# A change to a kernel

A Trainium2 kernel in raw Bass. Each change is traced through the code before it is run; then its result is given, and at the end why.

## The inputs

From the reference program:

~~~python
D_MODEL = 1024
BATCH = 1
SEQ = 512
DEPTH = 1
CHUNK = 64
N_META = 16
PAD = CHUNK - N_META
A_KDIM = 128
A_HEADS = D_MODEL // A_KDIM
A_FDIM = A_HEADS * A_KDIM
A_WIDTH = D_MODEL // 2
A_VDIM = A_WIDTH // A_HEADS
POOL_WINDOWS = (2, 4, 8, 16)
B_GROUPS = 4
B_WIDTH = D_MODEL // 2
B_GDIM = B_WIDTH // B_GROUPS
N_BRANCH = 2
SPLITS = (A_FDIM, 2 * A_FDIM, 2 * A_FDIM + A_WIDTH, 2 * A_FDIM + 2 * A_WIDTH,
          2 * A_FDIM + 2 * A_WIDTH + B_WIDTH, 2 * A_FDIM + 2 * A_WIDTH + B_WIDTH + D_MODEL)
IN_COLS = 2 * A_FDIM + 2 * A_WIDTH + B_WIDTH + N_BRANCH * D_MODEL
D_FF = ((8 * D_MODEL // 3 + 127) // 128) * 128
CONV_W = 3
EPS = 1e-6
DEPTH_2 = 2
HEAD_DIM = 64
N_Q_HEADS = 12
N_KV_HEADS_A = 4
N_MEM_HEADS = 4
N_MEM = 256
MIX_WIDTH = (N_Q_HEADS + N_MEM_HEADS) * HEAD_DIM
W_IN_A = (N_Q_HEADS + 2 * N_KV_HEADS_A + N_MEM_HEADS) * HEAD_DIM
W_IN_B = (3 * N_Q_HEADS + N_MEM_HEADS) * HEAD_DIM
WINDOW = 128
BLOCK = 128
GRID_W = 64
NA_ROWS_MAX = 8
NA_COLS = 16
def setup_inputs(seed=0):
    out = dict(first_inputs(seed))
    for name, value in second_inputs(seed + 1).items():
        if name != "x":
            out[name + "_2"] = value
    return out
def setup_inputs(seed=0):
    import zlib
    import numpy as np
    out = dict(_drawn_inputs(seed))
    spreads = {}
    factors = {'b_f': 8.0,
     'head_norm_g': 2.733,
     'conv_b': 8.0,
     'norm_mix_2': 6.479,
     'norm_ffn_2': 2.726,
     'norm_mem_2': 8.0,
     'norm_final_2': 2.875,
     'sink_a_2': 4.831}
    for name, (base, spread) in spreads.items():
        noise = np.random.default_rng([zlib.crc32(name.encode()), seed]).standard_normal(out[name].shape)
        drawn = base * np.exp(spread * noise) if base else spread * noise
        out[name] = __import__('jax').numpy.asarray(drawn.astype(out[name].dtype))
    for name, factor in factors.items():
        out[name] = (out[name] * factor).astype(out[name].dtype)
    return out
~~~

## The kernel

This version passes the check below. Parts that the changes do not touch are left out, as marked.

~~~python
from contextlib import ExitStack
import concourse.bass as bass
from concourse import mybir
from concourse.alu_op_type import AluOpType as ALU
ACT = mybir.ActivationFunctionType
AX = mybir.AxisListType
F32 = mybir.dt.float32
F32R = mybir.dt.float32r
U8 = mybir.dt.uint8
P = 128
D = 1024
KD = D // P
SEQ = 512
# ... lines 14 to 16 left out
EPS = 1e-6
# ... lines 18 to 25 left out
FT = DFF // P
FH = FT // 2
HD = 64
QH = 12
KVA = 4
MH = 4
AH = QH + MH
NMEM = 256
# ... lines 34 to 36 left out
SLOT = FH * P
UNIT = KD * P
def columns():
    at, n = {}, 0
# ... lines 41 to 43 left out
        at[name] = n
# ... lines 45 to 48 left out
    at, n = {}, 0
    for name, width in (("ident", P), ("ones", P), ("pair_ones", P), ("restart", T1), ("first_counts", 64),
                        ("eps", 1), ("slopes", QH)):
        at[name] = n
# ... lines 53 to 55 left out
def build(nc, t):
    pc, cc = columns(), constant_columns()
    ctx = ExitStack()
    with ctx:
        def sem(name):
            return ctx.enter_context(nc.semaphore(name))
        fixed = [(nc.sbuf_usable_end - nc.sbuf_bytes_remaining + 31) // 32 * 32]
        def sb(at, name, shape, dt=F32):
# ... lines 64 to 72 left out
        lbc = sb(fixed, "lbc", [P, 5, KD])
        stat = sb(fixed, "stat", [P, 13, 6])
# ... lines 75 to 80 left out
        w_hi = [sb(fixed, f"w_hi{i}", [P, SLOT], F32R) for i in range(2)]
        w_lo = [sb(fixed, f"w_lo{i}", [P, SLOT], F32R) for i in range(2)]
        H = sb(fixed, "H", [P, KD, T1])
        z_hi = sb(fixed, "z_hi", [P, KD, T1], F32R)
        z_lo = sb(fixed, "z_lo", [P, KD, T1], F32R)
        region = fixed[0]
        at = [region]
# ... lines 88 to 95 left out
        at = [first_rows]
# ... lines 97 to 102 left out
        at = [scratch]
        sq = [sb(at, f"sq{i}", [P, T1]) for i in range(2)]
        acc = sb(at, "acc", [P, T1])
        rstd = sb(at, "rstd", [P, T1])
        sig = sb(at, "sig", [P, T1])
# ... lines 108 to 111 left out
        at = [scratch + 5 * 4 * T1]
# ... lines 113 to 115 left out
        at = [region + 2 * HEADS * 4 * T1]
        mix_hi = sb(at, "mix_hi", [P, KD, T1], F32R)
        mix_lo = sb(at, "mix_lo", [P, KD, T1], F32R)
        at = [region]
        g_hi = sb(at, "g_hi", [P, FH, T1], F32R)
        g_lo = sb(at, "g_lo", [P, FH, T1], F32R)
# ... lines 122 to 129 left out
        mz_hi = sb(at, "mz_hi", [P, KD, NMEM], F32R)
        mz_lo = sb(at, "mz_lo", [P, KD, NMEM], F32R)
        ur, vr = cv[0], cv[1]
# ... lines 133 to 135 left out
        at = [scratch + 5 * 4 * T1]
        mk_at = at[0]
        mk = sb(at, "mk", [P, 2 * MH, NMEM])
        mv = sb(at, "mv", [P, 2 * 2, NMEM])
# ... lines 140 to 146 left out
        at = [region]
# ... lines 148 to 155 left out
        att_scale = sig
# ... lines 157 to 162 left out
        at = [fixed[0] - 2 * 4 * KD * T1]
# ... lines 164 to 172 left out
        at = [scratch]
        lf = sb(at, "lf", [P, T1])
        kk = sb(at, "kk", [P, T1])
        A = sb(at, "A", [P, T1])
# ... lines 177 to 189 left out
        B = sb(at, "B", [P, T1])
        ps = [ctx.enter_context(nc.psum_tensor(f"ps{i}", [P, 2, 512], F32)) for i in range(4)]
# ... lines 192 to 196 left out
        ones = con[:, cc["ones"]:cc["ones"] + P]
# ... lines 198 to 200 left out
        def vec(name, i=0):
            return par[:, bass.ds(pc[name] + i, 1)]
# ... lines 203 to 215 left out
        hi_done = sem("hi_done")
        lo_done = sem("lo_done")
        used = sem("used")
        ps_free = [sem(f"ps_free{i}") for i in range(2)]
# ... lines 220 to 237 left out
            def at(self, name, count):
                return self.sems[name], count + self.base[name]
# ... lines 240 to 252 left out
        n2, norm_a0, norm_f0, norm_a1, norm_f1 = rounds("late", late_counts, twice, late_counts,
                                                             {**late_counts, "z": KD}, late_counts)
        norm_a, norm_f = (norm_a0, norm_a1), (norm_f0, norm_f1)
        fin_x = sem("fin_x")
        ffn_counts = {"conv": 6 * FH, "sig": 2 * FH, "si": 2 * FH, "g": 2 * FH, "hi": 2 * FH, "lo": 2 * FH}
        f1, *ffn2 = rounds("ffn", ffn_counts, {**ffn_counts, "conv": 0}, {**ffn_counts, "conv": 0})
# ... lines 259 to 264 stand in the diff
        ATT_START = {"s": 12, "ls": 12, "t": 12, "pa": 1, "pd": 1, "y": 2, "out": 3, "bias": 3}
        atts = rounds("att", att_counts, {**att_counts, "sum": 0, "scaled": 14, "q_hi": 12, "q_lo": 12, "va": 2, "vd": 2}, start=ATT_START)
        last = stage("last", "sq", "acc", "z", "turned", "rows", "add", "sum", "root", "inv", "out_dve", "out_pool", "out_act")
        rpb_loaded = [sem(f"rpb_loaded{i}") for i in range(3)]
# ... lines 269 to 277 stand in the diff
            for half in "ab":
                STREAM += [(f"up{l}_{half}", 2 * FH, UNIT), (f"down{l}_{half}", 8, SLOT)]
        UNITS, WIDTHS = {}, []
        for name, count, width in STREAM:
            UNITS[name] = len(WIDTHS)
            WIDTHS += [width] * count
# ... lines 284 to 290 stand in the diff
            FREED[name] = so_far
            so_far = (so_far[0] + a, so_far[1] + b)
# ... lines 293 to 295 left out
        def psv(tokens, i):
            return ps[i][:, :, 0:HALF] if tokens == T1 else ps[i][:, 0, 0:tokens]
# ... lines 298 to 310 left out
        def first_scale(column, rows=P):
            return stat[0:rows, 5, column:column + 1]
        def turned_memory(k):
# ... lines 314 to 319 stand in the diff
            return (ps[0][:, 0, :], ps[0][:, 1, :], ps[1][:, 0, :])[r][:, 0:4 * HD]
        def v_bank(l, half, c):
# ... lines 322 to 327 left out
        HALF_SEQ, DONE = SEQ // 2, (KD - 1) * P
        def last_bank(m, half=0):
# ... lines 330 to 351 left out
        def h_tile(tokens, k):
            return H[:, k, :] if tokens == T1 else H[:, k, META:]
# ... lines 354 to 365 left out
        def cols(w, c0, kt=KD, k0=0, width=P):
            return w[k0 * P:(k0 + kt) * P, bass.ds(c0, width)].rearrange("(k p) c -> p k c", p=P)
# ... lines 368 to 370 left out
        def _(sp):
# ... lines 372 to 376 left out
            def load(n, s, src, kt=KD, width=P):
                sp.wait_ge(lo_done, n + 1)
                sp.dma_start(raw[s][:, 0:kt * width].rearrange("p (k c) -> p k c", k=kt), src)\
                  .then_inc(w_loaded[s], 16)
# ... lines 381 to 407 left out
            def ffn(tag, w_up, w_down):
                for b, half in enumerate("ab"):
                    if tag == "" and b == 1:
                        sp.wait_ge(used, UNITS["up_a"] + 2)
                        sp.dma_start(mem_rows[:, :, :], t["mem_2"][0].rearrange("(c p) d -> p c d", p=P))\
                          .then_inc(mem_loaded, 16)
                        sp.dma_start(att_con[:, :], t["attention_constants"]).then_inc(att_loaded, 16)
                    with sp.Fori(0, FH) as j:
# ... lines 416 to 433 stand in the diff
                    rows = slice(GRID_R - 1 - rq, 2 * GRID_R - 1 - rq)
                    sp.dma_start(rpb_raw[r][rq * BC:(rq + 1) * BC, :, :],
                                 t["rpb"][bass.ds(h, 1), :, rows, :].rearrange("o c r x -> (o c) r x"))\
                      .then_inc(rpb_loaded[r], 16)
            for l in range(2):
# ... lines 439 to 442 left out
                for i in range(qkw // (2 * P)):
                    if l == 1 and 2 <= i < 5:
                        sp.wait_ge(used, n + 2)
# ... lines 446 to 470 left out
        def _(pool):
# ... lines 472 to 510 left out
            def head(h):
# ... lines 512 to 528 left out
            def ffn_low(s, tokens):
                for b in range(2):
                    def body(j):
                        pool.wait_ge(*s.at("hi", b * FH + j + 1))
                        low(gv[:, 0:tokens], g_hi[:, j, 0:tokens], g_lo[:, j, 0:tokens], s["lo"])
                    with pool.Fori(0, FH) as j:
                        body(j)
# ... lines 536 to 542 stand in the diff
                pool.wait_ge(*s.at("q_lo", (8, 12)[l]))
                def biases(h, g, r):
# ... lines 545 to 577 left out
        def _(act):
            def split_hi(n, s, width=UNIT):
                act.wait_ge(w_loaded[s], (n - s) * 8 + 16)
                act.wait_ge(used, n + 1)
                act.activation(w_hi[s][:, 0:width], raw[s][:, 0:width], ACT.Copy).then_inc(hi_done, 1)
# ... lines 583 to 621 left out
            def late_root(s, tokens):
                n, width = pieces(tokens)
                act.wait_ge(*s.at("inv", 1))
                act.activation(stat[0:width, 1, 0:n], stat[0:width, 0, 0:n], ACT.Sqrt).then_inc(s["root"], 1)
# ... lines 626 to 764 left out
            def residual_squares(name, tokens, sems, g=None, g2=None, order=None):
                n, freed = UNITS[name], FREED[name]
# ... lines 767 to 773 left out
                                act.wait_ge(*sems.at("z_lo", m - 1))
                            act.activation(blocked(z), x, ACT.Identity, scale=g(m)).then_inc(sems["z"], 1)
                            act.wait_ge(*sems.at("z", m + 1))
                            act.activation(hi, z, ACT.Copy).then_inc(sems["z_hi"], 1)
                        elif g:
                            act.activation(hi, x, ACT.Identity, scale=g(m)).then_inc(sems["z_hi"], 1)
                        act.activation(square, x, ACT.Square).then_inc(sems["sq"], 1)
                        if g2:
                            act.activation((ur, vr)[s][:, 0:tokens], x, ACT.Square, scale=g2(m))\
                               .then_inc(sems["sq"], 1)
# ... lines 784 to 802 left out
            def memory_split():
                act.wait_ge(mem_turned, 1)
                for k in range(KD):
                    if k >= 4:
# ... lines 807 to 812 stand in the diff
                    act.wait_ge(last["turned"], m + 1)
                    act.activation(out_rows[:, :, m * P:(m + 1) * P],
                                   last_bank(m).rearrange("p (c f) -> p c f", c=CHUNKS), ACT.Copy)\
                       .then_inc(last["rows"], 1)
                act.preload_act_table_set("sqrt_and_others")
                for m in range(KD - 1):
                    s = m % 2
                    act.wait_ge(ps_free[s], freed[s] + 2 + m // 2)
                    if m >= 2:
                        act.wait_ge(last["acc"], m)
                    act.activation(sq[s][:, 0:SEQ], H[:, m, META:], ACT.Square).then_inc(last["sq"], 1)
# ... lines 824 to 846 left out
            def ffn(tag, tokens, s, norm, own, before=None, between=None, **scales):
                for b, half in enumerate("ab"):
# ... lines 849 to 852 left out
                    def body(j, width, first=False):
# ... lines 854 to 859 left out
                        if tag == "":
                            act.wait_ge(*s.at("conv", 3 * jj + 3))
                            act.activation(sig[:, 0:SEQ], cv[2][:, 0:SEQ], ACT.Sigmoid).then_inc(s["sig"], 1)
                        else:
                            act.wait_ge(ps_free[0], FREED[name][0] + 2 + j)
                            act.activation(sig[:, 0:tokens], ur[:, 0:tokens], ACT.Sigmoid).then_inc(s["sig"], 1)
                        split_hi(n + 2 * j + 3, 1, width)
                        act.wait_ge(*s.at("g", jj + 1))
                        act.activation(g_hi[:, j, 0:tokens], gv[:, 0:tokens], ACT.Copy).then_inc(s["hi"], 1)
# ... lines 869 to 873 left out
                    else:
                        peeled(act, FH, body, UNIT, SLOT)
                    if b and between:
# ... lines 877 to 911 stand in the diff
                def rounded_heads(m):
                    act.wait_ge(*s.at("scaled", m + 1))
# ... lines 914 to 917 left out
                    act.activation(hi, tile, ACT.Copy).then_inc(s["q_hi"], 1)
                for m in range(queries + keys + 2):
# ... lines 920 to 922 left out
                    if m == 0 and l == 1:
                        late_root(norm_a[l], SEQ)
# ... lines 925 to 930 stand in the diff
                    for j in range(2):
                        heads = ps[half][j * HD:(j + 1) * HD, 0:1, :]
# ... lines 933 to 937 left out
                        else:
                            head = 2 * (m - queries - keys) + j
# ... lines 940 to 942 left out
                def values_taken(half, count, width):
                    act.wait_ge(used, n + count * (half + 1) + 2)
# ... lines 945 to 954 left out
                def copy(h, memory, b):
                    _, width = span(memory, b)
# ... lines 957 to 997 left out
        def _(dve):
            def split_lo(n, s, width=UNIT):
                dve.wait_ge(hi_done, n + 1)
                dve.tensor_tensor(w_lo[s][:, 0:width], raw[s][:, 0:width], w_hi[s][:, 0:width].bitcast(F32),
                                  ALU.subtract).then_inc(lo_done, 1)
# ... lines 1003 to 1018 left out
                dve.tensor_tensor(yy, y, y, ALU.mult).then_inc(n1["inv"], 1)
                dve.wait_ge(n1["inv"], done + 3)
                dve.tensor_tensor(f, yy, v, ALU.mult).then_inc(n1["inv"], 1)
                dve.wait_ge(n1["inv"], done + 4)
                dve.tensor_scalar(f, f, -0.5, 1.5, ALU.mult, ALU.add).then_inc(n1["inv"], 1)
                dve.wait_ge(n1["inv"], done + 5)
                dve.tensor_tensor(better, y, f, ALU.mult).then_inc(n1["inv"], 1)
# ... lines 1026 to 1065 left out
                dve.tensor_scalar(v, ps[2][0:width, 0, 0:n], 1.0 / D, EPS, ALU.mult, ALU.add).then_inc(s["inv"], 1)
# ... lines 1067 to 1069 left out
                dve.tensor_tensor(yy, y, y, ALU.mult).then_inc(s["inv"], 1)
                dve.wait_ge(*s.at("inv", 3))
                dve.tensor_tensor(f, yy, v, ALU.mult).then_inc(s["inv"], 1)
                dve.wait_ge(*s.at("inv", 4))
                dve.tensor_scalar(f, f, -0.5, 1.5, ALU.mult, ALU.add).then_inc(s["inv"], 1)
                dve.wait_ge(*s.at("inv", 5))
                dve.tensor_tensor(better, y, f, ALU.mult).then_inc(s["inv"], 1)
                dve.wait_ge(*s.at("wide", 1))
            def late_mean(s, tokens):
                n, width = pieces(tokens)
                dve.wait_ge(*s.at("sum", 1))
                dve.tensor_scalar(stat[0:width, 0, 0:n], ps[2][0:width, 0, 0:n], 1.0 / D, EPS, ALU.mult, ALU.add)\
                   .then_inc(s["inv"], 1)
            def late_inverse(s, tokens, row=0, done=1, roots=1):
                n, width = pieces(tokens)
                v, root, y, yy, f, better = (stat[0:width, row + i, 0:n] for i in range(6))
                dve.wait_ge(*s.at("root", roots))
                dve.reciprocal(y, root).then_inc(s["inv"], 1)
                dve.wait_ge(*s.at("inv", done + 1))
                dve.tensor_tensor(yy, y, y, ALU.mult).then_inc(s["inv"], 1)
                dve.wait_ge(*s.at("inv", done + 2))
                dve.tensor_tensor(f, yy, v, ALU.mult).then_inc(s["inv"], 1)
                dve.wait_ge(*s.at("inv", done + 3))
                dve.tensor_scalar(f, f, -0.5, 1.5, ALU.mult, ALU.add).then_inc(s["inv"], 1)
                dve.wait_ge(*s.at("inv", done + 4))
                dve.tensor_tensor(better, y, f, ALU.mult).then_inc(s["inv"], 1)
# ... lines 1096 to 1104 left out
            def keys(h):
                if h:
                    dve.wait_ge(mx["turn"], 10 * (h - 1) + 2)
                    dve.wait_ge(mx["log_k"], h)
                dve.tensor_scalar(kk[:, :], qf[:, 2 * h + 1, :], lbc[:, 2, h:h + 1], lbc[:, 1, h:h + 1],
                                  ALU.mult, ALU.add).then_inc(mx["k"], 1)
# ... lines 1111 to 1126 left out
            dve.tensor_tensor(lbc[:, 4, :], par[:, pc["final_g"]:pc["final_g"] + KD],
                              par[:, pc["mix_g"]:pc["mix_g"] + KD], ALU.mult).then_inc(lb_step, 1)
# ... lines 1129 to 1293 left out
            def residual(name, tokens, sems, g=None, twice=False, order_in=None, order_out=None):
                n, freed = UNITS[name], FREED[name]
                if sems:
                    dve.memset(acc[:, 0:tokens], 0.0).then_inc(sems["acc"], 1)
                    if twice:
                        dve.memset(sig[:, 0:tokens], 0.0).then_inc(sems["acc"], 1)
                def add(m, s, i):
# ... lines 1301 to 1308 left out
                    dve.wait_ge(*sems.at("sq", done + 1))
                    dve.wait_ge(*sems.at("acc", done + 1 + twice))
                    dve.tensor_tensor(sums[:, 0:tokens], sums[:, 0:tokens], x[:, 0:tokens], ALU.add)\
                       .then_inc(sems["acc"], 1)
# ... lines 1313 to 1319 left out
                            dve.wait_ge(*sems.at("z_hi", m + 1))
                            if order_out:
                                dve.tensor_tensor(lo, (ur, vr)[s][:, 0:tokens], hi, ALU.subtract)\
                                   .then_inc(sems["z_lo"], 1)
                            else:
                                dve.scalar_tensor_tensor(lo, h_tile(tokens, m), g(m), hi, ALU.mult, ALU.subtract)\
                                   .then_inc(sems["z_lo"], 1)
# ... lines 1327 to 1346 left out
            def memory_split():
                for k in range(KD):
# ... lines 1349 to 1354 stand in the diff
                for m in range(KD - 1):
                    s = m % 2
                    dve.wait_ge(used, n + m + 3)
                    dve.tensor_tensor(H[:, m, META:], H[:, m, META:], psv(SEQ, s), ALU.add).then_inc(ps_free[s], 1)
                    dve.wait_ge(last["sq"], m + 1)
                    dve.wait_ge(last["acc"], m + 1)
                    dve.tensor_tensor(acc[:, 0:SEQ], acc[:, 0:SEQ], sq[s][:, 0:SEQ], ALU.add).then_inc(last["acc"], 1)
                    if m < 6:
                        split_lo(n + m + 2, s, SLOT)
                for half in range(2):
                    c, lo = 2 * half, half * HALF_SEQ
                    tile = H[:, KD - 1, META + lo:META + lo + HALF_SEQ]
                    dve.wait_ge(used, n + KD + 2 + half)
                    dve.tensor_tensor(tile, tile, ps[1][:, half, 0:HALF_SEQ], ALU.add).then_inc(last["add"], 1)
                    dve.wait_ge(last["add"], half + 1)
# ... lines 1370 to 1372 left out
                    v, root, y, yy, f, better = (stat[:, i, c:c + 2] for i in range(6))
                    done = 6 * half
                    dve.wait_ge(last["sum"], half + 1)
                    dve.tensor_scalar(v, ps[0][:, 1, c:c + 2], 1.0 / D, EPS, ALU.mult, ALU.add).then_inc(last["inv"], 1)
# ... lines 1377 to 1379 left out
                    dve.tensor_tensor(yy, y, y, ALU.mult).then_inc(last["inv"], 1)
                    dve.wait_ge(last["inv"], done + 3)
                    dve.tensor_tensor(f, yy, v, ALU.mult).then_inc(last["inv"], 1)
                    dve.wait_ge(last["inv"], done + 4)
                    dve.tensor_scalar(f, f, -0.5, 1.5, ALU.mult, ALU.add).then_inc(last["inv"], 1)
                    dve.wait_ge(last["inv"], done + 5)
                    dve.tensor_tensor(better, y, f, ALU.mult).then_inc(last["inv"], 1)
# ... lines 1387 to 1390 left out
            def ffn(tag, tokens, s, norm, own, before=None, between=None, **scales):
                for b, half in enumerate("ab"):
# ... lines 1393 to 1396 left out
                    def body(j, width, first=False):
# ... lines 1398 to 1433 left out
                        dve.wait_ge(ps_free[1], FREED[name][1] + 2 + j)
# ... lines 1435 to 1442 left out
                    else:
                        peeled(dve, FH, body, UNIT, SLOT)
                    if b and between:
# ... lines 1446 to 1490 stand in the diff
                first_key, keys = 6, (2, 6)[l]
                def scaled(m):
                    s_, pair = m % 2, m // 2
                    dve.wait_ge(ps_free[s_], freed[s_] + 2 + pair)
# ... lines 1495 to 1498 left out
                    else:
                        head = 2 * (m - first_key - keys)
# ... lines 1501 to 1503 left out
                def rest_heads(m):
# ... lines 1505 to 1511 left out
                    dve.tensor_tensor(lo, tile, hi.bitcast(F32), ALU.subtract).then_inc(s["q_lo"], 1)
# ... lines 1513 to 1516 left out
                for m in range(2 * pairs):
                    if 1 <= m <= first_key + keys:
                        rest_heads(m - 1)
                    split_lo(n + m + 2, m % 2, WIDTHS[n + m + 2])
# ... lines 1521 to 1526 stand in the diff
                    for c in range(2, 4):
                        x = dve.tensor_scalar(v_tok[:, c, half * width:(half + 1) * width],
# ... lines 1529 to 1548 left out
                def copy(h, memory, b):
                    _, width = span(memory, b)
# ... lines 1551 to 1647 left out
        def _(pe):
            uses = [0, 0]
            def products(s, k, w0, rhs_hi, rhs_lo, outs, first, last):
                rounded(s, k, w0, rhs_hi, rhs_lo, outs, first)
                return rest(s, k, w0, rhs_hi, outs, last)
            def rounded(s, k, w0, rhs_hi, rhs_lo, outs, first):
                for rhs, a in ((rhs_hi, first), (rhs_lo, False)):
                    for out, lo, width in outs:
                        pe.matmul(out, w_hi[s][:, w0 + k * P:w0 + (k + 1) * P], rhs[:, lo:lo + width],
                                  start=a, stop=False)
            def rest(s, k, w0, rhs_hi, outs, last):
                for out, lo, width in outs:
                    x = pe.matmul(out, w_lo[s][:, w0 + k * P:w0 + (k + 1) * P], rhs_hi[:, lo:lo + width],
                                  start=False, stop=last)
                return x
            def outs528(i):
                return [(ps[i][:, b, 0:HALF], b * HALF, HALF) for b in range(2)]
            def gemm(name, tokens, count, hi, lo, kt=KD, tile_ready=None, outs_of=None, after_unit=None, in_unit=None):
                n, freed = UNITS[name], FREED[name]
                def pair(i, tile_ready):
                    for s in range(2):
                        pe.wait_ge(ps_free[s], freed[s] + 1 + i)
                        if outs_of:
                            outs = outs_of(s)
                        else:
                            outs = outs528(s) if tokens == T1 else [(ps[s][:, 0, 0:tokens], 0, tokens)]
                        if tile_ready:
                            pe.wait_ge(lo_done, n + 2 * i + s + 3)
                            for k in range(kt):
                                if s == 0:
                                    tile_ready(k)
                                x = products(s, k, 0, hi[:, k, :], lo[:, k, :], outs, k == 0, k == kt - 1)
                                if in_unit and s == 1 and k == 3:
                                    in_unit()
                        else:
                            pe.wait_ge(hi_done, n + 2 * i + s + 1)
                            for k in range(kt):
                                rounded(s, k, 0, hi[:, k, :], lo[:, k, :], outs, k == 0)
                            pe.wait_ge(lo_done, n + 2 * i + s + 3)
                            for k in range(kt):
                                x = rest(s, k, 0, hi[:, k, :], outs, k == kt - 1)
                        x.then_inc(used, 1)
                        if after_unit and tile_ready and s == 0:
                            after_unit()
                if tile_ready:
                    pair(0, tile_ready)
                    with pe.Fori(0, count - 1) as i:
                        pair(i + 1, None)
                else:
                    with pe.Fori(0, count) as i:
                        pair(i, None)
            def late_tile(s):
                return lambda k: pe.wait_ge(*s.at("z_lo", k + 1))
# ... lines 1701 to 1746 left out
            def norm_spread(s, tokens, row=5, done=6, bank=0):
                n, width = pieces(tokens)
                pe.wait_ge(*s.at("inv", done))
                for c in range(n):
                    b, lo = divmod(c * width, HALF) if tokens == T1 else (bank, c * width)
                    x = pe.matmul(ps[3][:, b, lo:lo + width], stat[0:width, row, c:c + 1].to_broadcast([width, P]),
                                  ident[0:width, 0:width], start=True, stop=True)
                x.then_inc(s["wide"], 1)
# ... lines 1755 to 1932 left out
            x.then_inc(used, 1)
# ... lines 1934 to 1936 left out
            gemm("out", T1, 4, mix_hi, mix_lo, KD, lambda k: pe.wait_ge(brs["lo"], k + 3))
            def ffn(tag, tokens, s, norm, between=None):
                normed = SEQ if tag else T1
                for b, half in enumerate("ab"):
                    if b:
                        gemm(f"up{tag}_{half}", tokens, FH, z_hi, z_lo, KD, None, None if tag else conv_outs)
                    else:
                        gemm(f"up{tag}_{half}", tokens, FH, z_hi, z_lo, KD, late_tile(norm),
                             None if tag else conv_outs, lambda: norm_sum(norm, normed),
# ... lines 1946 to 1952 stand in the diff
                             lambda k: pe.wait_ge(*s.at("lo", 2 + b * FH + k)))
            def last_gemm(tile_ready):
                n, freed = UNITS["down1_b"], FREED["down1_b"]
# ... lines 1956 to 1963 left out
                def sums(half):
                    pe.wait_ge(last["acc"], KD)
                    pe.wait_ge(last["sq"], KD + half)
# ... lines 1967 to 1971 left out
                for m in range(KD - 1):
                    s = m % 2
                    outs = [(ps[s][:, 0, :], 0, SEQ)]
# ... lines 1975 to 1989 left out
                    x.then_inc(used, 1)
                pe.wait_ge(ps_free[1], freed[1] + 4)
                pe.wait_ge(lo_done, n + KD + 2)
                for half in range(2):
                    outs = [(ps[1][:, half, 0:HALF_SEQ], half * HALF_SEQ, HALF_SEQ)]
# ... lines 1995 to 2001 left out
                    for k in range(FH):
                        x = rest(1, k, 0, g_hi[:, k, :], outs, k == FH - 1)
# ... lines 2004 to 2009 stand in the diff
                    for c in range(2):
                        x = pe.transpose(turned_memory(k)[:, c * P:(c + 1) * P], mem_rows[:, c, k * P:(k + 1) * P],
# ... lines 2012 to 2052 stand in the diff
                n, freed, s = UNITS[f"v{l}"], FREED[f"out{l}"], atts[l]
                count, kt, width = ((2, 4, KVA * HD), (4, 2, 384))[l]
                def scores(h, r, n_, b, kv):
                    memory = n_ >= QH
                    _, width = span(memory, b)
                    bank = banks(r + b)[:, 0:width]
# ... lines 2059 to 2094 left out
                def turn(h, r, memory, b):
                    _, width = span(memory, b)
# ... lines 2097 to 2103 left out
                def values(h, r, memory, b, kv, n_):
                    _, width = span(memory, b)
                    if b == 0:
                        pe.wait_ge(*s.at("out", h - 2))
                    pe.wait_ge(*(s.at("pd", h + 1) if b == 3 else s.at("pa", 3 * h + (b + 1))))
                    for j in range(width // P):
                        block = key_block(memory, b, j)
                        if memory:
                            v = mv[:, 2 * l + block, (n_ - QH) * HD:(n_ - QH + 1) * HD]
                        else:
                            v = v_tok[:, block, kv * HD:(kv + 1) * HD]
                        x = pe.matmul(y_bank(r)[:, b * HD:(b + 1) * HD], pts[b % 2][:, j * P:(j + 1) * P], v,
                                      start=j == 0, stop=j == width // P - 1)
                    x.then_inc(s["y"], 1)
# ... lines 2118 to 2226 left out
~~~

## The check

Each version is built for the chip and then run in the instruction-level simulator with its race detector on. The run must end, and the outputs must be finite and agree with the reference within bounds. A version can fail by a data race, a semaphore race, a deadlock, NaN or inf, wrong values, a read of memory that it has not written, or a refusal by the build. The simulator fills memory that was never written with NaN and refuses most reads of bytes that still belong to an earlier tile. The race detector takes semaphore waits and drains, with what follows from them, as order. Queue order serves between TensorE's matmuls and transposes, except in the row-tile case below; on another engine it does not order a compute instruction's write after an earlier compute instruction's read, whatever the distance. It also counts as data races, when nothing orders them, two engines on one PSUM bank and 32-partition quadrant, reads included; two matmuls from different row tiles of one tiling mode into one bank and quadrant; and two Pool instructions in which different Q7 cores both read or both write the same 16 partitions, the cores being counted from each operand's start partition. A wait on an engine's compute instruction covers its earlier compute instructions. Most reads of SBUF or PSUM bytes last written under another tensor's name are refused, padding included.

## Change 1, to the kernel above

~~~diff
--- before.py
+++ after.py
@@ -259,6 +259,7 @@
         masks_ready = sem("masks_ready")
         mem_loaded, mem_step, mem_turned = sem("mem_loaded"), sem("mem_step"), sem("mem_turned")
         mem_hi, mem_lo = sem("mem_hi"), sem("mem_lo")
+        mem_keys, mem_values = sem("mem_keys"), sem("mem_values")
         att_counts = {"zero": 1, "scaled": 10, "q_hi": 8, "q_lo": 8, "va": 1, "vd": 1, "s": 4 * AH, "ls": 4 * AH, "max": 4 * MH, "neg": AH, "exp": 4 * AH, "t": 4 * AH,
                       "pa": 3 * AH, "pd": AH, "y": 4 * AH, "sum": QH, "inv": AH, "out": AH, "bias": QH,
                       "turned": KD, "hi": KD, "lo": KD}
@@ -269,9 +270,11 @@
         att_loaded, out_sent = sem("att_loaded"), sem("out_sent")
         STREAM = [("qf", 16, UNIT), ("v", 4, UNIT), ("pinog", 8, UNIT), ("gates", 16, UNIT), ("branch", 8, UNIT),
                   ("out", 8, UNIT)]
-        for half in "ab":
-            STREAM += [(f"up_{half}", 2 * FH, UNIT), (f"down_{half}", 8, SLOT)]
-        STREAM += [("mem", 8, UNIT)]
+        MERGED = [("down", 0), ("down", 1), ("mem", 0), ("down", 2), ("mem", 1), ("down", 3), ("mem", 2), ("down", 4),
+                  ("mem", 3), ("down", 5), ("mem", 4), ("down", 6), ("down", 7), ("mem", 5), ("mem", 6), ("mem", 7)]
+        STREAM += [("up_a", 2 * FH, UNIT), ("down_a", 8, SLOT), ("up_b", 2 * FH, UNIT)]
+        STREAM += [(("down_b" if u == 0 else f"merged{u}"), 1, SLOT if kind == "down" else UNIT)
+                   for u, (kind, _) in enumerate(MERGED)]
         for l in range(2):
             STREAM += [(f"qk{l}", (10, 14)[l], UNIT), (f"v{l}", (2, 8)[l], (UNIT, 2 * 384)[l]),
                        (f"out{l}", 8, UNIT)]
@@ -284,7 +287,6 @@
         FREED, so_far = {}, (0, 0)
         for name, a, b in ([("qf", 8, 8), ("v", 0, 1), ("pinog", 4, 4), ("gates", 8, 8),
                             ("out", 4, 4)] + [(f"{w}_{h}", c, c) for h in "ab" for w, c in (("up", FH), ("down", 4))]
-                           + [("mem", 4, 2)]
                            + [x for l in range(2) for x in
                               [(f"qk{l}", (5, 7)[l], (5, 7)[l]), (f"out{l}", 4, 4)]
                               + [(f"{w}{l}_{h}", c, c) for h in "ab" for w, c in (("up", FH), ("down", 4))]]):
@@ -314,6 +316,9 @@
             return ps[2 + k % 4 // 2][:, k % 2, k // 4 * NMEM:(k // 4 + 1) * NMEM]
         def ls(r, b):
             return (ls_first[:, b, :], ls_second[b][:, :], ls_third[:, b, :])[r]
+        def memory_bank(m, c=0):
+            i, b = (2, m % 4) if m % 4 < 2 else ((3, 0)[m // 4], c)
+            return ps[i][:, b, 0:NMEM]
         def y_slot(head):
             return chunked(y_heads[:, head // 2 * 2, :], 4)[:, :, head % 2 * HD:(head % 2 + 1) * HD]
         def y_bank(r):
@@ -416,18 +421,26 @@
                         n = UNITS[f"up{tag}_{half}"] + 2 * j
                         load(n, 0, cols(w_up, j * P + b * FH * P))
                         load(n + 1, 1, cols(w_up, j * P + (DFF + b * FH * P)))
+                    if tag == "" and b == 1:
+                        downs_and_memory()
+                        continue
                     with sp.Fori(0, 4) as i:
                         n = UNITS[f"down{tag}_{half}"] + 2 * i
                         load(n, 0, cols(w_down, i * (2 * P), FH, b * FH), FH)
                         load(n + 1, 1, cols(w_down, i * (2 * P) + P, FH, b * FH), FH)
+            def downs_and_memory():
+                w_down = t["w_down"][0]
+                for u, (kind, m) in enumerate(MERGED):
+                    n, s = UNITS["down_b"] + u, (UNITS["down_b"] + u) % 2
+                    if kind == "down":
+                        load(n, s, cols(w_down, m * P, FH, FH), FH)
+                        continue
+                    w = t["w_mem_kv_2"][m // 4]
+                    if m % 4 < 2:
+                        load(n, s, cols(w, m % 4 * P))
+                    else:
+                        load(n, s, cols(w, MH * HD, 4, 4 * (m % 2), MH * HD), 4, MH * HD)
             ffn("", t["w_up"][0], t["w_down"][0])
-            n = UNITS["mem"]
-            for l in range(2):
-                w = t["w_mem_kv_2"][l]
-                for s in range(2):
-                    load(n + 4 * l + s, s, cols(w, s * P))
-                for s in range(2):
-                    load(n + 4 * l + 2 + s, s, cols(w, MH * HD, 4, 4 * s, MH * HD), 4, MH * HD)
             def bias_load(h, r):
                 sp.wait_ge(*atts[1].at("bias", h - 2))
                 for rq in range(GRID_R):
@@ -536,7 +549,7 @@
             ffn_low(f1, SEQ)
             for l in range(2):
                 s = atts[l]
-                pool.wait_ge(used, UNITS[("mem", "qk1")[l]] + 2)
+                pool.wait_ge(used, UNITS[f"qk{l}"] + 2)
                 pool.memset(q_mem[HD:, :, :], 0.0).then_inc(s["zero"], 1)
                 pool.wait_ge(*s.at("zero", 1))
                 pool.wait_ge(att_loaded, 16)
@@ -807,6 +820,33 @@
                         act.wait_ge(mem_lo, k - 3)
                     act.activation(mz_hi[:, k, :], turned_memory(k), ACT.Identity, scale=vec("mem_g", k))\
                        .then_inc(mem_hi, 1)
+            def merged_squares():
+                n, freed, sums = UNITS["down_b"], FREED["down_b"], norm_a0
+                for u, (kind, m) in enumerate(MERGED):
+                    act.wait_ge(used, n + u + 3)
+                    split_hi(n + u + 2, (n + u) % 2, WIDTHS[n + u + 2])
+                    if kind == "down":
+                        i = m % 2
+                        x = h_tile(SEQ, m)
+                        act.wait_ge(ps_free[i], freed[i] + 2 + m // 2)
+                        act.activation(z_hi[:, m, 0:SEQ], x, ACT.Identity, scale=lbc[:, 4, m:m + 1])\
+                           .then_inc(sums["z_hi"], 1)
+                        if m >= 2:
+                            act.wait_ge(*sums.at("acc", 2 * m))
+                        act.activation(sq[i][:, 0:SEQ], x, ACT.Square).then_inc(sums["sq"], 1)
+                        act.activation((ur, vr)[i][:, 0:SEQ], x, ACT.Square, scale=vec("final_g", m))\
+                           .then_inc(sums["sq"], 1)
+                    elif m % 4 < 2:
+                        head = MH * (m // 4) + 2 * (m % 4)
+                        act.activation(mk[:, head, :], memory_bank(m), ACT.Copy)
+                        for j in range(2):
+                            x = act.activation(mk[j * HD:(j + 1) * HD, head + 1, :], memory_bank(m)[HD:, :], ACT.Copy)
+                        x.then_inc(mem_keys, 1)
+                    if m == 5 and kind == "mem":
+                        late_root(sums, SEQ)
+                    elif m == 6 and kind == "mem":
+                        act.wait_ge(*sums.at("inv", 9))
+                        act.activation(stat[:, 7, 0:4], stat[:, 6, 0:4], ACT.Sqrt).then_inc(sums["root"], 1)
             def last_squares():
                 n, freed = UNITS["down1_b"], FREED["down1_b"]
                 def rows(m):
@@ -877,35 +917,12 @@
                         between()
                     if b and not norm:
                         last_squares()
+                    elif b and tag == "":
+                        merged_squares()
                     else:
                         residual_squares(f"down{tag}_{half}", tokens, norm if b else None, **(scales if b else {}))
             ffn("", SEQ, f1, norm_a0, n2, memory_rows, memory_split,
                 g=lambda k: lbc[:, 4, k:k + 1], g2=lambda k: vec("final_g", k))
-            n = UNITS["mem"]
-            def memory_keys(l, t_):
-                act.wait_ge(used, n + 4 * l + t_ + 3)
-                head = MH * l + 2 * t_
-                act.activation(mk[:, head, :], ps[t_][:, 0, 0:NMEM], ACT.Copy)
-                for j in range(2):
-                    x = act.activation(mk[j * HD:(j + 1) * HD, head + 1, :], ps[t_][HD:, 0, 0:NMEM], ACT.Copy)
-                x.then_inc(ps_free[t_], 1)
-            split_hi(n + 2, 0)
-            memory_keys(0, 0)
-            split_hi(n + 3, 1)
-            late_root(norm_a0, SEQ)
-            memory_keys(0, 1)
-            split_hi(n + 4, 0)
-            act.wait_ge(*norm_a0.at("inv", 9))
-            act.activation(stat[:, 7, 0:4], stat[:, 6, 0:4], ACT.Sqrt).then_inc(norm_a0["root"], 1)
-            split_hi(n + 5, 1)
-            memory_keys(1, 0)
-            split_hi(n + 6, 0)
-            memory_keys(1, 1)
-            split_hi(n + 7, 1)
-            act.wait_ge(*norm_a0.at("wide", 2))
-            act.activation(att_scale[:, 0:SEQ], ps[3][:, 1, :], ACT.Copy).then_inc(norm_a0["copied"], 1)
-            split_hi(n + 8, 0)
-            split_hi(n + 9, 1)
             def layer(l):
                 n, freed = UNITS[f"qk{l}"], FREED[f"qk{l}"]
                 queries, keys, s = 6, (2, 6)[l], atts[l]
@@ -925,6 +942,9 @@
                     split_hi(n + m + 2, half, WIDTHS[n + m + 2])
                     if m == 0 and l == 1:
                         late_scale(norm_a[l], SEQ, att_scale)
+                    elif m == 0:
+                        act.wait_ge(*norm_a0.at("wide", 2))
+                        act.activation(att_scale[:, 0:SEQ], ps[3][:, 1, :], ACT.Copy).then_inc(norm_a0["copied"], 1)
                     act.wait_ge(used, n + m + 3)
                     if 2 <= m < queries + keys:
                         act.wait_ge(*s.at("q_lo", m - 1))
@@ -1349,6 +1369,51 @@
                     dve.wait_ge(mem_hi, k + 1)
                     dve.scalar_tensor_tensor(mz_lo[:, k, :], turned_memory(k), vec("mem_g", k),
                                              mz_hi[:, k, :].bitcast(F32), ALU.mult, ALU.subtract).then_inc(mem_lo, 1)
+            def merged_residual():
+                n, freed, s = UNITS["down_b"], FREED["down_b"], norm_a0
+                def chain_one():
+                    late_mean(s, SEQ)
+                    late_inverse(s, SEQ)
+                    dve.wait_ge(*s.at("inv", 6))
+                    dve.tensor_tensor(stat[:, 11, 0:4], stat[:, 5, 0:4], stat[:, 5, 0:4], ALU.mult).then_inc(s["inv"], 1)
+                    dve.wait_ge(*s.at("inv", 7))
+                    dve.tensor_tensor(stat[:, 10, 0:4], stat[:, 11, 0:4], ps[2][:, 0, 4:8], ALU.mult)\
+                       .then_inc(s["inv"], 1)
+                    dve.wait_ge(*s.at("inv", 8))
+                    dve.tensor_scalar(stat[:, 6, 0:4], stat[:, 10, 0:4], 1.0 / D, EPS, ALU.mult, ALU.add)\
+                       .then_inc(s["inv"], 1)
+                def chain_two():
+                    late_inverse(s, SEQ, 6, 9, 2)
+                    dve.wait_ge(*s.at("inv", 14))
+                    dve.tensor_tensor(stat[:, 12, 0:4], stat[:, 11, 0:4], stat[:, 5, 0:4], ALU.mult)\
+                       .then_inc(s["inv"], 1)
+                dve.memset(acc[:, 0:SEQ], 0.0).then_inc(s["acc"], 1)
+                dve.memset(sig[:, 0:SEQ], 0.0).then_inc(s["acc"], 1)
+                for u, (kind, m) in enumerate(MERGED):
+                    i = m % 2
+                    if kind == "down":
+                        dve.wait_ge(used, n + u + 3)
+                        dve.tensor_tensor(h_tile(SEQ, m), h_tile(SEQ, m), psv(SEQ, i), ALU.add).then_inc(ps_free[i], 1)
+                    split_lo(n + u + 2, (n + u) % 2, WIDTHS[n + u + 2])
+                    if kind == "down":
+                        dve.wait_ge(*s.at("z_hi", m + 1))
+                        dve.wait_ge(ps_free[i], freed[i] + 2 + m // 2)
+                        dve.scalar_tensor_tensor(z_lo[:, m, 0:SEQ], h_tile(SEQ, m), lbc[:, 4, m:m + 1],
+                                                 z_hi[:, m, 0:SEQ].bitcast(F32), ALU.mult, ALU.subtract)\
+                           .then_inc(s["z_lo"], 1)
+                        for j, (total, x) in enumerate(((acc, sq[i]), (sig, (ur, vr)[i]))):
+                            dve.wait_ge(*s.at("sq", 2 * m + j + 1))
+                            dve.wait_ge(*s.at("acc", 2 * m + j + 1))
+                            dve.tensor_tensor(total[:, 0:SEQ], total[:, 0:SEQ], x[:, 0:SEQ], ALU.add)\
+                               .then_inc(s["acc"], 1)
+                    elif m % 4 == 3:
+                        dve.wait_ge(used, n + u + 3)
+                        l, bank = m // 4, (3, 0)[m // 4]
+                        dve.tensor_copy(mv[:, 2 * l:2 * l + 2, :], ps[bank][:, :, 0:NMEM]).then_inc(mem_values, 1)
+                    if kind == "mem" and m == 5:
+                        chain_one()
+                    elif kind == "mem" and m == 6:
+                        chain_two()
             def last_residual():
                 n = UNITS["down1_b"]
                 dve.memset(acc[:, 0:SEQ], 0.0).then_inc(last["acc"], 1)
@@ -1446,45 +1511,14 @@
                         between()
                     if b and not norm:
                         last_residual()
+                    elif b and tag == "":
+                        merged_residual()
                     else:
                         residual(f"down{tag}_{half}", tokens, norm if b else None, **(scales if b else {}))
             ffn("", SEQ, f1, norm_a0, n2, memory_rows, memory_split, g=lambda k: lbc[:, 4, k:k + 1], twice=True)
-            n = UNITS["mem"]
-            def memory_values(l):
-                dve.wait_ge(used, n + 4 * l + 6)
-                dve.tensor_copy(mv[:, 2 * l:2 * l + 2, :], ps[0][:, :, 0:NMEM]).then_inc(ps_free[0], 1)
             def final_scaled(k):
                 dve.scalar_tensor_tensor(h_tile(SEQ, k), h_tile(SEQ, k), vec("final_g", k), psv(SEQ, 3),
                                          ALU.mult, ALU.mult).then_inc(fin_x, 1)
-            s = norm_a0
-            split_lo(n + 2, 0)
-            split_lo(n + 3, 1)
-            late_mean(s, SEQ)
-            late_inverse(s, SEQ)
-            dve.wait_ge(*s.at("inv", 6))
-            dve.tensor_tensor(stat[:, 11, 0:4], stat[:, 5, 0:4], stat[:, 5, 0:4], ALU.mult).then_inc(s["inv"], 1)
-            dve.wait_ge(*s.at("inv", 7))
-            dve.tensor_tensor(stat[:, 10, 0:4], stat[:, 11, 0:4], ps[2][:, 0, 4:8], ALU.mult).then_inc(s["inv"], 1)
-            dve.wait_ge(*s.at("inv", 8))
-            dve.tensor_scalar(stat[:, 6, 0:4], stat[:, 10, 0:4], 1.0 / D, EPS, ALU.mult, ALU.add).then_inc(s["inv"], 1)
-            split_lo(n + 4, 0)
-            late_inverse(s, SEQ, 6, 9, 2)
-            dve.wait_ge(*s.at("inv", 14))
-            dve.tensor_tensor(stat[:, 12, 0:4], stat[:, 11, 0:4], stat[:, 5, 0:4], ALU.mult).then_inc(s["inv"], 1)
-            memory_values(0)
-            split_lo(n + 5, 1)
-            dve.wait_ge(*s.at("wide", 1))
-            for k in range(3):
-                final_scaled(k)
-            split_lo(n + 6, 0)
-            for k in range(3, 6):
-                final_scaled(k)
-            split_lo(n + 7, 1)
-            for k in range(6, KD):
-                final_scaled(k)
-            split_lo(n + 8, 0)
-            memory_values(1)
-            split_lo(n + 9, 1)
             def layer(l):
                 s = atts[l]
                 n, freed = UNITS[f"qk{l}"], FREED[f"qk{l}"]
@@ -1521,6 +1555,8 @@
                     if m == 0:
                         dve.wait_ge(*norm_a[l].at("copied", 1))
                     scaled(m)
+                    if l == 0 and m < KD:
+                        final_scaled(m)
                 n = UNITS[f"v{l}"]
                 def values_taken(half, count, width):
                     dve.wait_ge(used, n + count * (half + 1) + 2)
@@ -1946,7 +1982,9 @@
                              lambda: norm_spread(norm, normed))
                     if b and between:
                         between()
-                    if b and tag == "1":
+                    if b and tag == "":
+                        merged_gemm(lambda k: pe.wait_ge(*s.at("lo", 2 + FH + k)))
+                    elif b and tag == "1":
                         last_gemm(lambda k: pe.wait_ge(*s.at("lo", 2 + FH + k)))
                     else:
                         gemm(f"down{tag}_{half}", tokens, 4, g_hi, g_lo, FH,
@@ -2004,6 +2042,66 @@
                     x.then_inc(used, 1)
                 sums(1)
                 turn(KD - 1, 1, 2)
+            def merged_gemm(tile_ready):
+                n, freed = UNITS["down_b"], FREED["down_b"]
+                def down(u, m):
+                    s, i = (n + u) % 2, m % 2
+                    outs = [(ps[i][:, 0, :], 0, SEQ)]
+                    pe.wait_ge(ps_free[i], freed[i] + 1 + m // 2)
+                    if m == 0:
+                        pe.wait_ge(lo_done, n + u + 3)
+                        for k in range(FH):
+                            tile_ready(k)
+                            x = products(s, k, 0, g_hi[:, k, :], g_lo[:, k, :], outs, k == 0, k == FH - 1)
+                        return x
+                    pe.wait_ge(hi_done, n + u + 1)
+                    for k in range(FH):
+                        rounded(s, k, 0, g_hi[:, k, :], g_lo[:, k, :], outs, k == 0)
+                    pe.wait_ge(lo_done, n + u + 3)
+                    for k in range(FH):
+                        x = rest(s, k, 0, g_hi[:, k, :], outs, k == FH - 1)
+                    return x
+                def keys(u, m):
+                    s, outs = (n + u) % 2, [(memory_bank(m), 0, NMEM)]
+                    pe.wait_ge(mem_keys, 2 * (m // 4))
+                    pe.wait_ge(hi_done, n + u + 1)
+                    for k in range(KD):
+                        rounded(s, k, 0, mz_hi[:, k, :], mz_lo[:, k, :], outs, k == 0)
+                    pe.wait_ge(lo_done, n + u + 3)
+                    for k in range(KD):
+                        x = rest(s, k, 0, mz_hi[:, k, :], outs, k == KD - 1)
+                    return x
+                def values(u, m):
+                    s = (n + u) % 2
+                    pe.wait_ge(lo_done, n + u + 3)
+                    if m == 6:
+                        pe.wait_ge(ps_free[0], freed[0] + 5)
+                    for kk_ in range(4):
+                        k = 4 * (m % 2) + kk_
+                        for zz, ww, a, b in ((mz_hi, w_hi, k == 0, False), (mz_lo, w_hi, False, False),
+                                             (mz_hi, w_lo, False, k == KD - 1)):
+                            for c in range(2):
+                                x = pe.matmul(memory_bank(m, c), zz[:, k, c * P:(c + 1) * P],
+                                              ww[s][:, kk_ * NMEM:(kk_ + 1) * NMEM], start=a, stop=b)
+                        if (m, kk_) == (6, 1):
+                            pe.wait_ge(*norm_a0.at("acc", 2 * KD + 2))
+                            for i, sums in enumerate((acc, sig)):
+                                for c in range(4):
+                                    y = pe.matmul(ps[2][:, 0, 4 * i + c:4 * i + c + 1], sums[:, c * P:(c + 1) * P],
+                                                  ones[:, 0:1], start=True, stop=True)
+                            y.then_inc(norm_a0["sum"], 1)
+                        elif (m, kk_) == (7, 2):
+                            norm_spread(norm_a0, SEQ)
+                    return x
+                pe.wait_ge(mem_lo, KD)
+                for u, (kind, m) in enumerate(MERGED):
+                    if kind == "down":
+                        x = down(u, m)
+                    elif m % 4 < 2:
+                        x = keys(u, m)
+                    else:
+                        x = values(u, m)
+                    x.then_inc(used, 1)
             def memory_turned():
                 pe.wait_ge(mem_step, 6)
                 for k in range(KD):
@@ -2012,41 +2110,13 @@
                                          ident)
                 x.then_inc(mem_turned, 1)
             ffn("", SEQ, f1, n2, memory_turned)
-            n, freed = UNITS["mem"], FREED["mem"]
-            pe.wait_ge(mem_lo, KD)
-            for l in range(2):
-                for s in range(2):
-                    pe.wait_ge(ps_free[s], freed[s] + 1 + (2 * l, l)[s])
-                    pe.wait_ge(lo_done, n + 4 * l + s + 3)
-                    for k in range(KD):
-                        x = products(s, k, 0, mz_hi[:, k, :], mz_lo[:, k, :], [(ps[s][:, 0, 0:NMEM], 0, NMEM)],
-                                     k == 0, k == KD - 1)
-                    x.then_inc(used, 1)
-                if l == 0:
-                    pe.wait_ge(*norm_a0.at("acc", 2 * KD + 2))
-                    for i, sums in enumerate((acc, sig)):
-                        for c in range(4):
-                            x = pe.matmul(ps[2][:, 0, 4 * i + c:4 * i + c + 1], sums[:, c * P:(c + 1) * P],
-                                          ones[:, 0:1], start=True, stop=True)
-                    x.then_inc(norm_a0["sum"], 1)
-                else:
-                    norm_spread(norm_a0, SEQ, 12, 15, 1)
-                pe.wait_ge(ps_free[0], freed[0] + 2 + 2 * l)
-                for s in range(2):
-                    pe.wait_ge(lo_done, n + 4 * l + s + 5)
-                    for kk_ in range(4):
-                        k = 4 * s + kk_
-                        for zz, ww, a, b in ((mz_hi, w_hi, k == 0, False), (mz_lo, w_hi, False, False),
-                                             (mz_hi, w_lo, False, k == KD - 1)):
-                            for c in range(2):
-                                x = pe.matmul(ps[0][:, c, 0:NMEM], zz[:, k, c * P:(c + 1) * P],
-                                              ww[s][:, kk_ * NMEM:(kk_ + 1) * NMEM], start=a, stop=b)
-                    x.then_inc(used, 1)
-                if l == 0:
-                    norm_spread(norm_a0, SEQ)
             def layer(l):
                 if l == 0:
-                    gemm("qk0", SEQ, 5, z_hi, z_lo, KD, late_tile(norm_a0))
+                    def first_ready(k):
+                        pe.wait_ge(*norm_a0.at("z_lo", k + 1))
+                        if k == 4:
+                            norm_spread(norm_a0, SEQ, 12, 15, 1)
+                    gemm("qk0", SEQ, 5, z_hi, z_lo, KD, first_ready)
                 else:
                     gemm("qk1", SEQ, 7, z_hi, z_lo, KD, late_tile(norm_a1), None,
                          lambda: norm_sum(norm_a1, SEQ), lambda: norm_spread(norm_a1, SEQ))
~~~

### Trace

1. Hunks in order.
- Semaphores `mem_keys`, `mem_values` are added.
- STREAM: `down_b` and `mem` become 16 single units, n to n+15, ordered d0 d1 m0 d2 m1 d3 m2 d4 m3 d5 m4 d6 d7 m5 m6 m7.
- FREED loses `("mem", 4, 2)`.
- `memory_bank`: keys m0/m4 in `ps[2]` bank 0, m1/m5 in bank 1; values m2/m3 in `ps[3]`, m6/m7 in `ps[0]`, both banks (c=0,1).
- SP: loads follow MERGED.
- Pool: its wait becomes `UNITS["qk0"] + 2`.
- ACT: `merged_squares` replaces the residual squares and memory keys; the `att_scale` copy moves to qk0, m=0.
- DVE: `merged_residual`, with the statistics chains and `mv` copies inside; `final_scaled` moves into layer 0.
- PE: `merged_gemm`; the second spread moves to `first_ready`, k=4.

2. Semaphore offsets. `split_lo` of unit x waits `hi_done` x+1. PE waits `lo_done` x+3 for unit x, and `load` waits `lo_done` n+1 for unit n-2's low split. So `lo_done` carries an offset of 2: x+3 means the low split of unit x is done. `used` carries the same offset: unit x is consumed at x+3, matching `act.wait_ge(used, n + u + 3)`.

3. Weight slots and widths. Slot `(n+u)%2` equals the slot of unit n+u+2, and `WIDTHS[n + u + 2]` gives its size. The preceding `peeled(..., UNIT, SLOT)` prepares units n and n+1, both down units. A value unit loads 4*256 = 1024 columns, which is UNIT. This agrees on SP, ACT, DVE and PE.

4. Does the first trip hang? u=0: PE waits `lo_done` n+3 and the `g` tiles, then increments `used` to n+3. DVE adds into H and increments `ps_free[0]`; ACT passes `used`, makes `split_hi(n+2)`, then passes `ps_free` freed+2. DVE's `split_lo(n+2)` needs `hi_done` n+3, which ACT issues before its `ps_free` wait. No cycle.
Middle trip, u=5 (d3): ACT waits `acc` 6 before reusing `sq[1]`. Two memsets plus two adds for each of d0 and d1 make 6, so the reuse follows d1's adds.

5. Does the tail hang? DVE at u=13 issues `split_lo(n+15)`, then `chain_one`, which waits for `sum`. PE gives that at (m, kk_) = (6, 1), u=14, needing only `lo_done` n+17, from DVE's u=12. ACT's `late_root` follows its u=13 split and m5 copies. PE at u=15 needs `lo_done` n+18, issued before `chain_one`. At (7, 2) the spread waits `inv` 6, the end of the reciprocal steps. ACT's second root waits `inv` 9, also from `chain_one`. Then `chain_two` gets `root` 2. The tail proceeds.

6. Is `ps[2]` bank 0 free when the sums are written at (6, 1)? ACT's m4 key copies at u=10 read it. PE has waited `lo_done` n+17, hence DVE's `split_lo(n+14)`, hence ACT's `split_hi(n+14)` at u=12, queued after those copies. The wait covers earlier ACT instructions. For m4 and m5, the earlier contents of `ps[2]` are covered by `pe.wait_ge(mem_keys, 2 * (m // 4))`, which is 2.

7. Is `ps[3]` bank 0 free for the spread at (7, 2)? DVE copied m2/m3 out at u=8, and `inv` 6 is a later DVE instruction. Covered. `turned_memory` used `ps[2]` and `ps[3]`; `pe.wait_ge(mem_lo, KD)` puts that before all merged units.

8. `ps[0]` for m6: `pe.wait_ge(ps_free[0], freed[0] + 5)` requires the four even down units to have been added. d6 at u=11 is the last of them. So the values begin safely.

9. Who protects `ps[0]` after m7? DVE reads it at u=15:
`dve.wait_ge(used, n + u + 3)`, that is n+18, then
`dve.tensor_copy(mv[:, 2 * l:2 * l + 2, :], ps[bank][:, :, 0:NMEM]).then_inc(mem_values, 1)` with bank = 0. It increments `mem_values`, not `ps_free[0]`. No printed line waits on `mem_values`.
The next PE writer is `gemm("qk0", ...)`, pair 0, s=0, into `ps[0][:, 0, 0:512]`. Its waits are:
- `pe.wait_ge(ps_free[0], freed[0] + 1)`. With the `mem` row gone, `FREED["qk0"]` is `down_b`'s base plus 4, so the target is base+5: exactly the value m6 already met.
- `pe.wait_ge(lo_done, n + 2 * i + s + 3)` with UNITS["qk0"] = n+16, so n+19: the low split of unit n+16.
- `z_lo` k+1 for k=0, met since d0.

10. Does `lo_done` n+19 happen to cover the copy? `split_lo(n + u + 2)` for unit n+16 is issued at u=14, before `chain_two`. The copy is at u=15, after `split_lo(n+17)`. The wait does not cover that engine's instructions after the counted increment, so n+19 does not cover it.
The `inv` 15 wait in `first_ready` comes only at k=4, after four tiles have been written into the bank, and its increment ends `chain_two`, also before the copy. The ACT-side waits reach DVE no further than these.

11. What happens then? PE increments `used` to n+18 at the end of m7 and goes straight into qk0's first matmul with `start=True`, while DVE waits for that same increment before reading `ps[0]`. The DVE read and the PE write share bank 0 of `ps[0]` on all four quadrants, with nothing between them. The PSUM page of the Trainium skill says such simultaneous access raises a collision, and that software must guard by bank and quadrant. Besides the conflict, the matmul can overwrite the values before they reach `mv`.
The removed block used to close this: `memory_values` incremented `ps_free[0]` and FREED counted it.

12. Remaining places. `final_scaled` lost its explicit `wide` 1 wait; in layer 0 DVE waits `copied` 1 first, ACT having waited `wide` 2, which follows `wide` 1 on PE. It reads `ps[3]` bank 0 while the ACT copy read bank 1. Closed.
`mk` and `mv` are now written while `ur`/`vr` are live; the lines placing `cv` are left out, so overlap there cannot be decided.

13. Forecast. The unordered pair of step 9 exists on every schedule: DVE's m7 copy out of `ps[0]` against qk0's first matmul into bank 0. No deadlock, bad count or width found before it would stop the run earlier. Wrong values in `mv` could follow, but the race detector should speak first. A data race is expected.

Verdict before the run: it fails with a data race (chance of passing: 4 in 100).

### Result

The version failed with a data race.

~~~text
PsumBankConflict: PSUM bank conflict (core 0): DVE READ(ps0) and the earlier PE WRITE(ps0) both use PSUM bank 0, partitions 0-31, and nothing orders them: the earlier instruction is PE instruction #5685 and engine DVE is only synchronized with PE instructions through #5673.
Prior Instruction I-10325 :  PE Matmult out=[dt.float32@ps0_set:[[1024, 128], [1, 512]]] in=[dt.float32r@z_hi_64_set+1584:[[4224, 128], [1, 512]], dt.float32r@w_lo0_61_set+384:[[1408, 128], [1, 128]]] start_tensor_calc=False stop_tensor_calc=False tile_size=(128, 128) tile_position=(0, 0) 
Current Instruction I-5108 : DVE TensorCopy wait:S[used]>=130 out=[dt.float32@mv_106_set+512:[[1024, 128], [1, 512]]] in=[dt.float32@ps0_set:[[1024, 128], [512, 2], [1, 256]]]  update:S[mem_values]++1
~~~

## Trying a fix

Steps 9 and 10 found it. With n = 112, DVE's `used` >= 130 is m7; PE #5685 is 12 matmuls past #5673, the tile k=3 low product of `qk0`. PE must wait for both increments of `mem_values`; `ps_free[0]` keeps its counts.

~~~diff
--- before.py
+++ after.py
@@ -2113,4 +2113,5 @@
             def layer(l):
                 if l == 0:
+                    pe.wait_ge(mem_values, 2)
                     def first_ready(k):
                         pe.wait_ge(*norm_a0.at("z_lo", k + 1))
~~~

The m3 and m7 copies make exactly 2, so `qk0` writes `ps[0]` only after the second. The copy needs `used` n+18, already issued by PE, and ACT's `split_hi` of unit n+17 needs no more than that, so no cycle forms. No other count moves. The remaining risk is a hidden fault in the moved `final_scaled` or in left-out placements; the run already passed almost all merged units, which weighs against one there. Chance of passing: 84 in 100.

The patched version passed the check.

The run confirms that waiting for both `mem_values` increments orders the pair, which cures the fault without more order than needed; a chip was not tried. The overlap of `qk0`'s first tiles with `chain_two` and the m7 copy is given up. The forecast's "needs no more than that" is false: `split_hi` of unit n+17 also waits `w_loaded`, whose load needs `lo_done` n+18, met at u=13. The conclusion of no cycle stands.

## Why change 1 failed

The rule is the PSUM page's in the Trainium skill: two engines on one bank and quadrant must be ordered. It says that colliding reads mostly return wrong data, and `qk0` can overwrite the values anyway, so a chip is harmed (not run).

The passing kernel was protected by `memory_values` incrementing `ps_free[0]`, counted in the removed `("mem", 4, 2)`.

The trace in hindsight. Step 9 decided it, with step 10 ruling out cover through `lo_done` n+19.

One slip, in step 5: "needing only `lo_done` n+17". PE at m6 also waits `ps_free[0]` freed+5, and before the sums `acc` 2·KD+2 = 18. DVE meets these by u=11 and u=12, so the conclusion stands.

Step 12 left the `mk`/`mv` overlap open because the `cv` lines are not printed. The patched version shares that placement and passed, which settles it for the simulator only.

To carry over. When a PSUM read's release moves from a counted semaphore such as `ps_free` to a new one, and the matching entry leaves the base table, find the next access to that bank and quadrant from another engine, a read included, and check that its waits, with what follows from them, place it after the read.
